# A change to a kernel

A Trainium2 kernel in Tile for eight cores. Each change is traced through the code before it is run; then its result is given, and at the end why.

## The inputs

From the reference program:

~~~python
D_MODEL = 1024
BATCH = 1
SEQ = 512
DEPTH = 2
CHUNK = 64
N_MEM = 256
HEAD_DIM = 64
A_HEADS = 6
A_WIDTH = A_HEADS * HEAD_DIM
A_DECAY_LORA = 32
A_ICLR_LORA = 32
A_VRES_LORA = 32
A_GATE_LORA = 64
A_GN_EPS = 64e-5
A_PROJ = 3 * A_WIDTH + A_DECAY_LORA + A_ICLR_LORA + A_GATE_LORA
B_HEADS = 6
B_WIDTH = B_HEADS * HEAD_DIM
B_PREV_CHUNKS = 8
B_BAND = (B_PREV_CHUNKS + 1) * CHUNK
REL_MAX = 256
N_REL = CHUNK - 1 + REL_MAX + 1
C_GROUPS = 4
C_GROUP_DIM = 64
C_WIDTH = C_GROUPS * C_GROUP_DIM
POOL_WINDOWS = (2, 4, 8, 16)
MIX_WIDTH = A_WIDTH + B_WIDTH + C_WIDTH
IN_PROJ = A_PROJ + 3 * B_WIDTH + C_WIDTH
X_HEADS = 4
X_HEAD_DIM = D_MODEL // X_HEADS
D_FF = 2816
RMS_EPS = 1e-6
NEG_INF = -1e30
kernel_name = "hybrid_rwkv7_chunkattn_pool_macaron"
~~~

The reference program's inputs, by name, type and shape, before any split over the cores:

~~~text
x: bfloat16 [1, 512, 1024]
mem: bfloat16 [1, 256, 1024]
norm_ffn1: bfloat16 [2, 1024]
ffn1_wi: bfloat16 [2, 1024, 5632]
ffn1_wo: bfloat16 [2, 2816, 1024]
norm_mix: bfloat16 [2, 1024]
w_in: bfloat16 [2, 1024, 2688]
w_out: bfloat16 [2, 1024, 1024]
a_mu: bfloat16 [2, 1280]
a_w0: bfloat16 [2, 384]
a_w_up: bfloat16 [2, 32, 384]
a_a0: bfloat16 [2, 384]
a_a_up: bfloat16 [2, 32, 384]
a_g_up: bfloat16 [2, 64, 384]
a_k_k: bfloat16 [2, 384]
a_k_a: bfloat16 [2, 384]
a_r_k: bfloat16 [2, 6, 64]
a_gn_g: bfloat16 [2, 384]
a_gn_b: bfloat16 [2, 384]
a_v0: bfloat16 [1, 384]
a_v_down: bfloat16 [1, 384, 32]
a_v_up: bfloat16 [1, 32, 384]
b_q_gain: bfloat16 [2, 64]
b_k_gain: bfloat16 [2, 64]
b_rel_bias: bfloat16 [2, 6, 320]
c_pool_w: bfloat16 [2, 4, 64, 64]
c_pool_scale: bfloat16 [2, 256]
norm_cross: bfloat16 [2, 1024]
norm_mem: bfloat16 [2, 1024]
x_wq: bfloat16 [2, 1024, 1024]
x_wkv: bfloat16 [2, 1024, 2048]
x_wo: bfloat16 [2, 1024, 1024]
x_q_gain: bfloat16 [2, 256]
x_k_gain: bfloat16 [2, 256]
norm_ffn2: bfloat16 [2, 1024]
ffn2_wi: bfloat16 [2, 1024, 5632]
ffn2_wo: bfloat16 [2, 2816, 1024]
~~~

## The kernel

This version passes the check below. Parts that the changes do not touch are left out, as marked.

~~~python
import numpy as np
import ml_dtypes
import concourse.bass as bass
from concourse import mybir
from concourse.kernels.custom_comms import mesh
BF = mybir.dt.bfloat16
H = mybir.dt.float16
FR = mybir.dt.float32r
F32 = mybir.dt.float32
I32 = mybir.dt.int32
ALU = mybir.AluOpType
ACT = mybir.ActivationFunctionType
AX = mybir.AxisListType.X
G8 = [list(range(8))]
W8 = ("core_a", "core_b", "hbm")
L, D, T, DFF = 2, 1024, 512, 2816
HT = 256
FS = DFF // 8
FJ = [(0, 128), (128, 128), (256, 96)]
EPS = 1e-6
GN_EPS = 64e-5
EM = float(np.exp(-0.5))
CS = 2.0 ** -5
def input_shard_spec():
    return {
        "ffn1_wo": (None, None, W8),
        "ffn2_wo": (None, None, W8),
        "w_out": (None, None, W8),
        "x_wo": (None, None, W8),
        "norm_mix": (None, W8),
        "norm_cross": (None, W8),
        "norm_ffn2": (None, W8),
        "x_wq": (None, None, ("core_a", "core_b")),
    }
# ... lines 35 to 57 left out
def _bands():
    i = np.arange(128)
    p, f = i[:, None], i[None, :]
    out = np.zeros((2, 128, 6, 128), np.float32)
    for c, wins in enumerate(((2, 4), (8, 16))):
        for g, win in enumerate(wins):
            inw = (p <= f) & (p > f - win)
            cnt = np.minimum(f + 1, win).astype(np.float32)
            out[c, :, 3 * g + 0] = inw / cnt - (p == f)
            out[c, :, 3 * g + 1] = inw / float(win) - (p == f)
            out[c, :, 3 * g + 2] = ((p - 128) > (f - win)) / float(win)
    return out.reshape(2, 128, 768).astype(np.float16)
def _relsel():
    x = np.arange(640)
    idx = np.clip(511 - x, -63, 256) + 63
    j = np.zeros((384, 640), np.float32)
    j[idx, x] = 1.0
    return j.astype(ml_dtypes.bfloat16)
def kernel(tc, ins, outs):
    nc = tc.nc
    V, S, G, PE, SY = nc.vector, nc.scalar, nc.gpsimd, nc.tensor, nc.sync
    pid = nc.s_assert_within(SY.snap(SY.partition_id()), 0, 7, skip_runtime_bounds_check_because='core index is in 0..7')
    s6 = nc.s_assert_within(SY.snap((pid + 2) >> 3), 0, 1, skip_runtime_bounds_check_because='core index is in 0..7')
    s7 = nc.s_assert_within(SY.snap((pid + 1) >> 3), 0, 1, skip_runtime_bounds_check_because='core index is in 0..7')
    hd = nc.s_assert_within(SY.snap(pid - s6 - s7), 0, 5, skip_runtime_bounds_check_because='core index is in 0..7')
    vcol = nc.s_assert_within(SY.snap(pid * 64 + s6 * 1280 + s7 * 64), 0, 2688 - 64 - 768, skip_runtime_bounds_check_because='core index is in 0..7')
    acol = nc.s_assert_within(SY.snap(pid * 64 + s6 * 64 + s7 * 64), 0, 2688 - 64 - 2048, skip_runtime_bounds_check_because='core index is in 0..7')
    cn, carr = _consts()
    cdram = nc.inline_tensor(carr, name="k_consts")
# ... lines 87 to 97 left out
    erev = nc.dram_tensor("k_erev", [L, 640], BF)
    import contextlib
    es = contextlib.ExitStack()
    with es:
        S.preload_act_table_set("exp_and_others")
# ... lines 103 to 111 left out
        def P(shape, dt, tag):
            return cp.tile(shape, dt, name=tag, tag=tag)
        ONE = set("mvg mvT mvd mdv nhd fsg oxb oot xsq xpr nst nhf nhl xqT nsq mk2 mt1 mav mkr fth mkn mbo myc mpts selL".split())
        def W(shape, dt, tag):
            return (w1 if tag in ONE else wk).tile(shape, dt, name=tag, tag=tag)
        def W3(shape, tag):
            return w3.tile(shape, FR, name=tag, tag=tag)
        def RX(shape, tag, dt=H):
            return rx.tile(shape, dt, name=tag, tag="rx")
        def W1(shape, tag, dt=H, name=None):
            return w1.tile(shape, dt, name=name or tag, tag=tag)
        def ps(pool, shape, dt=F32, tag="t"):
            return pool.tile(shape, dt, name=f"ps_{tag}", tag=tag)
        def acc():
            return ps(pacc, [128, 512], F32, "acc")
        def sm(shape=(128, 512), dt=F32):
            t = ps(psm, [128, 512] if dt == F32 else [128, 1024], dt, "sm" if dt == F32 else "sm")
            return t
        def rw():
            return ps(prw, [128, 512], F32, "rw")
        NF = cn.index("tot") + 1
# ... lines 133 to 140 left out
        CR = {n: conr[:, i * 128:(i + 1) * 128] for i, n in enumerate(cn[:NF])}
        C = {n: con[:, i * 128:(i + 1) * 128] for i, n in enumerate(cn[NF:])}
# ... lines 143 to 158 left out
        def wtile(key, shape):
            nm = key[0].replace("ffn1", "ffn").replace("ffn2", "ffn")
            pool, tag = (wp, nm) if nm in ("ffn_wi", "ffn_wo") else \
                (cp, nm)
            wt[key] = pool.tile(shape, BF, name="w_" + "_".join(map(str, key)), tag="w_" + tag)
            return wt[key]
        def q(fn):
            pend.append(fn)
        def dma(out, in_):
            return SY.dma_start(out=out, in_=in_)
        def load_wi(l, nm):
            t = wtile((nm + "_wi", l), [128, 8, 2 * FS])
            src = ins[nm + "_wi"][l].rearrange("(k p) f -> p k f", p=128)
            for k in range(0, 8, 4):
                for c in (0, 1):
                    q(lambda k=k, c=c: dma(t[:, k:k + 4, c * FS:(c + 1) * FS],
                                           src[:, k:k + 4, bass.ds(pid * FS + c * DFF, FS)]))
        def load_wo(l, nm):
            t = wtile((nm + "_wo", l), [128, 8, 3, 128])
            src = ins[nm + "_wo"][l].rearrange("(r h) c -> r (h c)", h=FS)
            for z in (0, 4):
                q(lambda z=z: dma(t[:, z:z + 4, 0:2, :].rearrange("p r j c -> p r (j c)"),
                                  src[z:z + 4, 0:256 * 128].rearrange("r (p x) -> p r x", x=256)))
            q(lambda: dma(t[0:96, :, 2, :], src[:, 256 * 128:].rearrange("r (p x) -> p r x", x=128)))
        def load_mix(l):
            t = wtile(("win", l), [128, 8, 512])
            src = ins["w_in"][l].rearrange("(k p) f -> p k f", p=128)
            cols = [(0, 64 * pid, 64), (64, 64 * pid + 384, 64),
                    (128, vcol + 768, 64), (192, 1152, 128),
                    (320, 64 * pid + 1280, 64), (384, 64 * pid + 1664, 64),
                    (448, acol + 2048, 64)]
            for o, c, n in cols:
                if isinstance(c, int):
                    q(lambda o=o, c=c, n=n: dma(t[:, :, o:o + n], src[:, :, c:c + n]))
                else:
                    q(lambda o=o, c=c, n=n: dma(t[:, :, o:o + n], src[:, :, bass.ds(c, n)]))
        def load_wout(l):
            t = wtile(("wout", l), [128, 8, 128])
            s = ins["w_out"][l]
            q(lambda: dma(t[0:64, 0:6, :], s[0:384].rearrange("(h p) c -> p h c", p=64)))
            q(lambda: dma(t[64:128, 0:6, :], s[384:768].rearrange("(h p) c -> p h c", p=64)))
            q(lambda: dma(t[:, 6:8, :], s[768:1024].rearrange("(h p) c -> p h c", p=128)))
        def load_kv(l):
            t = wtile(("xk", l), [128, 8, 256])
            src = ins["x_wkv"][l].rearrange("(k p) f -> p k f", p=128)
            q(lambda: dma(t[:], src[:, :, bass.ds((pid >> 1) * 256, 256)]))
            t2 = wtile(("xv", l), [128, 8, 128])
            q(lambda: dma(t2[:], src[:, :, bass.ds(pid * 128 + 1024, 128)]))
            t3 = wtile(("xo", l), [128, 8, 128])
            q(lambda: dma(t3[:], ins["x_wo"][l].rearrange("(k p) c -> p k c", p=128)))
        def load_q(l):
            t = wtile(("xq", l), [128, 8, 256])
            q(lambda: dma(t[:], ins["x_wq"][l].rearrange("(k p) c -> p k c", p=128)))
        plan = {}
        def place(keys):
            n = len(keys)
            for z, fn in enumerate(pend):
                plan.setdefault(keys[z * n // len(pend)], []).append(fn)
            pend.clear()
        def flush():
            for fn in pend:
                fn()
            pend.clear()
        def pump(key, inst):
            for fn in plan.pop(key, []):
                d = fn()
                tc.add_manual_dep(d.ins, inst.ins.name,
                                  mybir.DependencyInfo(mybir.DependencyClass.Sync, mybir.DependencyReason.DATA),
                                  reason="pace")
        SY.dma_start(out=grow[0:2, :], in_=ins["norm_ffn1"][:, bass.ds(pid * 128, 128)])
# ... lines 229 to 239 left out
        NV = 320 + 128 + 6 * 64 + 128
        NR = NV + 640
        row = cp.tile([2, NR], BF, name="row", tag="memT")
        def rowload(o, n, src):
            SY.dma_start(out=row[:, o:o + n], in_=src)
# ... lines 245 to 294 left out
        relj = cp.tile([128, 3, 640], BF, name="relj", tag="w_xq")
        dma(relj[:], rdram.rearrange("(k p) c -> p k c", p=128))
        memt = []
        def load_mem(t):
            if t == 0:
                memt.append(RX([128, 2, 1024], "memin", BF))
            return dma(memt[0][:, t, :], ins["mem"][0, t * 128:(t + 1) * 128, :])
        load_mix(0)
        q(lambda: dma(bands[:], bdram[bass.ds(s7, 1), :, :].rearrange("o p c -> (o p) c")))
        place([("in", 0, "ffn1", h, j) for h in range(2) for j in range(3)])
        for t in range(2):
            q(lambda t=t: load_mem(t))
        load_kv(0)
        load_wout(0)
        place([("pr", 0, 0, t) for t in range(2)] + [("lp", 0, 0, t) for t in range(2)])
        for l in range(L):
            load_wi(l, "ffn2")
            load_wo(l, "ffn2")
            load_q(l)
            place([("neu", l, 0, v) for v in range(5)] + [("pr", l, 1, t) for t in range(2)])
            if l == 0:
                load_mix(1)
                place([("neu", 0, 1, v) for v in range(5)])
                load_kv(1)
                load_wout(1)
                place([("x", 0, 0), ("x", 0, 1)])
                load_wi(1, "ffn1")
                place([("in", 0, "ffn2", 1, 2)])
                load_wo(1, "ffn1")
                place([("out", 0, "ffn2", 1)])
        gps = sm(dt=BF)
        PE.transpose(gps[:, 0:32], grow[0:32, :], ident[0:32, 0:32])
        gcol = P([128, 32], F32, "gcol")
        V.tensor_copy(out=gcol[:], in_=gps[:, 0:32])
        xr = [P([128, HT], F32, f"xr{h}") for h in range(2)]
        Sx = [P([128, HT], F32, f"Sx{h}") for h in range(2)]
        sinv = [P([128, 2], F32, f"sinv{h}") for h in range(2)]
        meaner = P([8, 2], FR, "meaner")
        V.tensor_scalar(out=meaner[:], in0=onesR[0:8, 0:2].bitcast(F32), scalar1=1.0 / D, scalar2=None, op0=ALU.mult)
        isel = P([128, 128], BF, "isel")
        V.tensor_scalar(out=isel[:], in0=ident, scalar1=seln[:, 0:1], scalar2=None, op0=ALU.mult)
        vb = {}
        def prep_params(l):
            sl = W([2, 128], BF, "selL")
            V.tensor_copy(out=sl[:], in_=ident[0:2, l:l + 1].to_broadcast([2, 128]))
            t = W1([128, NR], "A4", BF, "vbt")
            tk = P([128, 704], BF, f"vb{l}")
            o = 0
            while o < NR:
                n = min(512, NR - o)
                p = sm()
                PE.matmul(p[:, 0:n], lhsT=sl[:], rhs=row[:, o:o + n], start=True, stop=True)
                S.copy(out=t[:, o:o + n], in_=p[:, 0:n])
                o += n
                yield 0.5
            V.tensor_copy(out=tk[:, 0:320], in_=t[:, 0:320])
            V.tensor_copy(out=tk[:, 320:704], in_=t[:, 448:832])
            d = {"mu": tk[:, 0:320]}
            V.tensor_scalar(out=tk[:, 128:192], in0=t[:, 128:192], scalar1=seln[:, 0:1], scalar2=None, op0=ALU.mult)
            o = 448
            for nm in ("kk", "ka", "rk", "gng", "gnb", "v0"):
                d[nm] = tk[:, o - 128:o - 64]
                o += 64
            gk = P([128, 64], F32, f"gk{l}")
            V.scalar_tensor_tensor(out=gk[:], in0=t[:, o:o + 64], scalar=8.0, in1=t[:, o + 64:o + 128],
                                   op0=ALU.mult, op1=ALU.mult)
            d["gk"] = gk
            o += 128
            pwh = P([128, 128], H, f"pwh{l}")
            V.scalar_tensor_tensor(out=pwh[:], in0=pwa[:, l, :], scalar=seln[:, 1:2], in1=t[:, o:o + 128],
                                   op0=ALU.mult, op1=ALU.mult)
            pwb[l] = pwh
            o += 128
            gx = P([128, 256], F32, f"gx{l}")
            V.scalar_tensor_tensor(out=gx[:], in0=t[:, o:o + 256], scalar=16.0, in1=t[:, o + 256:o + 512],
                                   op0=ALU.mult, op1=ALU.mult)
            d["gx"] = gx
            hk = P([128, 64], BF, f"hk{l}")
            V.tensor_scalar(out=hk[:], in0=d["ka"], scalar1=0.5, scalar2=None, op0=ALU.mult)
            ok = P([128, 64], F32, f"ok{l}")
            V.tensor_scalar(out=ok[:], in0=d["ka"], scalar1=-0.5, scalar2=1.0, op0=ALU.mult, op1=ALU.add)
            d["hk"], d["ok"] = hk, ok
            b = P([128, 192], BF, f"bib{l}")
            V.memset(b[:], 0.0)
            V.tensor_copy(out=b[0:1, 0:128], in_=t[0:1, 320:448])
            V.tensor_scalar(out=upb[l][64:128, 128:192], in0=upb[l][64:128, 128:192], scalar1=0.5, scalar2=None,
                            op0=ALU.mult)
            V.tensor_copy(out=b[64:128, 128:192], in_=upb[l][64:128, 128:192])
            bib[l] = b
            rp = sm(dt=BF)
            PE.transpose(rp[:, 0:3], relc[:, l, :], ident[0:3, 0:3])
            rT = W([128, 4], BF, "relT")
            V.tensor_copy(out=rT[:, 0:3], in_=rp[:, 0:3])
            ev = W1([1, 640], "pm0", BF, "erv")
            for o, n in ((0, 320), (320, 320)):
                p = sm()
                for k in range(3):
                    PE.matmul(p[0:1, 0:n], lhsT=rT[:, k:k + 1], rhs=relj[:, k, o:o + n],
                              start=(k == 0), stop=(k == 2))
                V.tensor_copy(out=ev[0:1, o:o + n], in_=p[0:1, 0:n])
                yield 1.0
            SY.dma_start(out=erev[l:l + 1, :], in_=ev[:])
            ms = P([128, 512], BF, f"mst{l}")
            e0 = erev[l:l + 1, 0:512]
            G.memset(ms[64:128, 448:512], -1e30)
            SY.dma_start(out=ms[0:64, :], in_=bass.AP(e0.tensor, e0.offset, [[1, 64], [1, 512]]))
            SY.dma_start(out=ms[64:128, 0:448], in_=bass.AP(e0.tensor, e0.offset + 64, [[1, 64], [1, 448]]))
            d["mst"] = ms
            vb[l] = d
        kvx, flags = {}, set()
        stts = []
        for l in range(L):
            stts.append(None)
        def need(flag):
            while flag not in flags:
                yield None
        def exchange(out, in_, pat="R p f -> S p R f", stream=None, rearrange=False):
            f = mesh.tile_mesh_alltoall_device if rearrange else mesh.tile_mesh_allgather_device
            f(tc, out, in_, pat, replica_groups=G8, stream=stream)
        def rsq_ops(x, n, tag, np_=128, dst=None):
            out = x if dst is None else dst
            y = wk.tile([np_, n], F32, name="rsqy", tag="rsqy" + tag)
            t = wk.tile([np_, n], F32, name="rsqt", tag="rsqt" + tag)
            ops = [lambda: V.tensor_scalar(out=y[:].bitcast(I32), in0=x.bitcast(I32), scalar1=-0.5,
                                           scalar2=1597463007.0, op0=ALU.mult, op1=ALU.add)]
            for it in range(2):
                dst = out if it == 1 else y[:]
                ops.append(lambda: V.tensor_tensor(out=t[:], in0=y[:], in1=y[:], op=ALU.mult))
                ops.append(lambda: V.scalar_tensor_tensor(out=t[:], in0=t[:], scalar=-0.5, in1=x,
                                                          op0=ALU.mult, op1=ALU.mult))
                ops.append(lambda dst=dst: V.scalar_tensor_tensor(out=dst, in0=t[:], scalar=1.5, in1=y[:],
                                                                  op0=ALU.add, op1=ALU.mult))
            return ops
        def weave(a, b):
            for z in range(max(len(a), len(b))):
                if z < len(a):
                    a[z]()
                if z < len(b):
                    b[z]()
        def rsq(x, n, tag, np_=128):
            weave(rsq_ops(x, n, tag, np_), [])
        def spread(col, scalar2=None):
            dgt = W([128, 2, 128], FR, "ndg")
            V.tensor_scalar(out=dgt[:, 0, :], in0=ident, scalar1=col[:, 0:1], scalar2=None, op0=ALU.mult)
            S.activation(out=dgt[:, 1, :], in_=ident, func=ACT.Copy, scale=col[:, 1:2])
            rs = sm()
            PE.matmul(rs[:, 0:HT], lhsT=onesR, rhs=dgt[:].rearrange("p a b -> p (a b)"), start=True, stop=True)
            return rs
        def first_norm(h):
            v = W([128, 2], F32, "nxs")
            xb = xin[h]
            xs = RX([128, 2, 1024], f"xs{h}", H)
            for t in range(2):
                S.activation(out=xs[:, t, :], in_=xb[:, t, :], func=ACT.Square, accum_out=v[:, t:t + 1])
            V.tensor_scalar(out=v[:], in0=v[:], scalar1=1.0 / D, scalar2=EPS, op0=ALU.mult, op1=ALU.add)
            r = W([128, 2], F32, "nr_")
            weave(rsq_ops(v[:], 2, "n", dst=r[:]), [])
            V.tensor_scalar(out=xs[:, 0, :], in0=xb[:, 0, :], scalar1=r[:, 0:1], scalar2=None, op0=ALU.mult)
            S.activation(out=xs[:, 1, :], in_=xb[:, 1, :], func=ACT.Copy, scale=r[:, 1:2])
            ht = RX([128, 8, HT], "ht")
            for z in range(2):
                p = sm(dt=H)
                for t in range(2):
                    for k in range(4):
                        PE.transpose(p[:, k * HT + t * 128:k * HT + (t + 1) * 128],
                                     xs[:, t, (4 * z + k) * 128:(4 * z + k + 1) * 128], identH)
                if z == 0:
                    for k in range(4):
                        S.activation(out=ht[:, k, :], in_=p[:, k * HT:(k + 1) * HT], func=ACT.Copy,
                                     scale=gcol[:, 24 + k:25 + k])
                else:
                    V.tensor_tensor(out=ht[:, 4:8, :], in0=p[:].rearrange("p (k t) -> p k t", k=4),
                                    in1=gcol[:, 28:32].unsqueeze(2).to_broadcast([128, 4, HT]), op=ALU.mult)
            yield 3.0
            V.scalar_tensor_tensor(out=sinv[h][:], in0=v[:], scalar=1.0 / CS, in1=r[:], op0=ALU.mult, op1=ALU.mult)
            xp = sm(dt=BF)
            for t in range(2):
                PE.transpose(xp[:, t * 128:(t + 1) * 128], xown[:, 2 * h + t, :], ident)
            V.tensor_copy(out=xr[h][:], in_=xp[:, 0:HT])
            rs = spread(r)
            S.activation(out=Sx[h][:], in_=rs[:, 0:HT], func=ACT.Copy, scale=CS)
            return ht
        def norm_send(h, gi, kind):
            with tc.high_priority():
                hn = W([128, HT], H, "nhn")
                V.scalar_tensor_tensor(out=hn[:], in0=xr[h][:], scalar=gcol[:, gi:gi + 1], in1=Sx[h][:],
                                       op0=ALU.mult, op1=ALU.mult)
                if kind == "cross":
                    hd4 = W([128, 8, 128], H, "mE")
                    V.tensor_copy(out=hd4[:].rearrange("p (a b) f -> p a (b f)", a=4),
                                  in_=hn[:].unsqueeze(1).to_broadcast([128, 4, HT]))
                    ht = RX([128, 8, 128], "xht")
                    exchange(ht[:], hd4[:], "R p S f -> S p R f", stream=f"s{h}", rearrange=True)
                else:
                    ht = RX([128, 8, HT], "ht")
                    exchange(ht[:], hn[:], stream=f"s{h}")
                sq = W([128, HT], FR, "mbkt")
                S.activation(out=sq[:], in_=xr[h][:], func=ACT.Square)
                p = sm()
                PE.matmul(p[0:1, 0:HT], lhsT=onesR[:, 0:1], rhs=sq[:], start=True, stop=True)
                st = W([1, HT], FR, "nst")
                V.tensor_copy(out=st[:], in_=p[0:1, 0:HT])
                st8 = W([8, HT], FR, "nst8")
                exchange(st8[:], st[:], "R p f -> S (R p) f", stream=f"n{h}")
            yield 1.0
            with tc.high_priority():
                if kind == "lo":
                    hf = W([128, HT], F32, "fth")
                    V.scalar_tensor_tensor(out=hf[:], in0=xr[h][:], scalar=gcol[:, gi:gi + 1], in1=Sx[h][:],
                                           op0=ALU.mult, op1=ALU.mult)
                    hl = W([128, HT], H, "nhl")
                    V.tensor_tensor(out=hl[:], in0=hf[:], in1=hn[:], op=ALU.subtract)
                    htl = RX([128, 8, HT], "htl")
                    exchange(htl[:], hl[:], stream=f"l{h}")
            yield 3.0
            with tc.high_priority():
                pc = sm()
                for t in range(2):
                    PE.matmul(pc[:, 2 * t:2 * t + 2], lhsT=st8[:, t * 128:(t + 1) * 128], rhs=meaner[:], start=True, stop=True)
                v = W([128, 2], F32, "nxs")
                V.tensor_scalar(out=v[:], in0=pc[:, 0:4:2], scalar1=EPS, scalar2=None, op0=ALU.add)
                r = W([128, 2], F32, "nr_")
                weave(rsq_ops(v[:], 2, "n", dst=r[:]), [])
                f = W([128, 2], F32, "nf_")
                V.tensor_tensor(out=f[:], in0=r[:], in1=sinv[h][:], op=ALU.mult)
                if kind == "cross":
                    fe = W([128, 4], F32, "nfe")
                    V.tensor_tensor(out=fe[:, 0:2], in0=f[:], in1=seln[:, 2:4], op=ALU.mult)
                    V.tensor_tensor(out=fe[:, 2:3], in0=fe[:, 0:1], in1=fe[:, 1:2], op=ALU.add)
                    V.tensor_tensor(out=fe[:, 3:4], in0=fe[:, 2:3], in1=fe[:, 2:3], op=ALU.mult)
                    V.reciprocal(out=fe[:, 0:1], in_=fe[:, 3:4])
                    V.tensor_scalar(out=fe[:, 0:1], in0=fe[:, 0:1], scalar1=256 * EPS, scalar2=None, op0=ALU.mult)
                    return ht, fe
                if kind != "ffn":
                    return ht, (htl if kind == "lo" else None), f
                rs = spread(f)
                F = W([128, HT], F32, "nF")
                S.copy(out=F[:], in_=rs[:, 0:HT])
                V.scalar_tensor_tensor(out=sinv[h][:], in0=v[:], scalar=1.0 / CS, in1=r[:], op0=ALU.mult, op1=ALU.mult)
                V.scalar_tensor_tensor(out=Sx[h][:], in0=Sx[h][:], scalar=CS, in1=F[:], op0=ALU.mult, op1=ALU.mult)
            return ht, F
        def ffn_in(l, nm, h, ht, F):
            w = wt[(nm + "_wi", l)]
            hid = [RX([128, 8, HT], f"hid{j}") for j in range(3)]
            for j, (o, n) in enumerate(FJ):
                cs = slice(j, 256, 2) if j < 2 else slice(256, FS)
                pgu = acc()
                pg, pu = pgu[:, 0:HT], pgu[:, HT:2 * HT]
                for k in range(8):
                    PE.matmul(pg[0:n, 0:HT], lhsT=w[:, k, 0:FS][:, cs], rhs=ht[:, k, :], start=(k == 0), stop=(k == 7))
                for k in range(8):
                    PE.matmul(pu[0:n, 0:HT], lhsT=w[:, k, FS:2 * FS][:, cs], rhs=ht[:, k, :],
                              start=(k == 0), stop=(k == 7))
                if F is not None:
                    gt = W([128, HT], F32, "fgt")
                    V.tensor_tensor(out=gt[0:n], in0=pg[0:n, 0:HT], in1=F[0:n], op=ALU.mult)
                    gv = gt[0:n]
                else:
                    gv = pg[0:n, 0:HT]
                th = W([128, HT], F32, "fth")
                a = S.activation(out=th[0:n], in_=gv, func=ACT.Tanh, scale=0.5)
                sg = gt if F is not None else W([128, HT], F32, "fgt")
                V.scalar_tensor_tensor(out=sg[0:n], in0=th[0:n], scalar=1.0, in1=gv, op0=ALU.add, op1=ALU.mult)
                hh = W([128, HT], H, f"fhh{j}")
                V.scalar_tensor_tensor(out=hh[0:n], in0=sg[0:n], scalar=0.5 if F is None else 0.5 / CS,
                                       in1=pu[0:n, 0:HT], op0=ALU.mult, op1=ALU.mult)
                exchange(hid[j][0:n], hh[0:n, :], stream=f"h{j}{h}")
                pump(("in", l, nm, h, j), a)
                yield 1.9
            yield 3.0
            return hid
        def ffn_out(l, nm, h, hid, F):
            w = wt[(nm + "_wo", l)]
            po = acc()
            i = 0
            for j, (o, n) in enumerate(FJ):
                for r in range(8):
                    PE.matmul(po[:, 0:HT], lhsT=w[0:n, r, j, :], rhs=hid[j][0:n, r, :],
                              start=(i == 0), stop=(i == 23))
                    i += 1
            if F is None:
                a = V.scalar_tensor_tensor(out=xr[h][:], in0=po[:, 0:HT], scalar=0.5, in1=xr[h][:],
                                           op0=ALU.mult, op1=ALU.add)
            else:
                tp = W([128, HT], F32, "fgt")
                V.scalar_tensor_tensor(out=tp[:], in0=po[:, 0:HT], scalar=0.5 * CS, in1=F[:],
                                       op0=ALU.mult, op1=ALU.mult)
                a = V.tensor_tensor(out=xr[h][:], in0=tp[:], in1=xr[h][:], op=ALU.add)
            pump(("out", l, nm, h), a)
            yield 1.2
        mtl = []
        def mem_setup():
# ... lines 587 to 599 left out
            for z in range(4):
# ... lines 601 to 605 left out
                for l in range(L):
                    gc = gcol[:, 8 + 8 * l + 2 * z:10 + 8 * l + 2 * z]
                    if l == 0:
                        V.tensor_tensor(out=mtl[l][:, 2 * z:2 * z + 2, :],
                                        in0=p[:, 0:512].rearrange("p (k t) -> p k t", k=2),
                                        in1=gc.unsqueeze(2).to_broadcast([128, 2, HT]), op=ALU.mult)
                    else:
                        for k in range(2):
                            S.activation(out=mtl[l][:, 2 * z + k, :], in_=p[:, k * HT:(k + 1) * HT], func=ACT.Copy,
                                         scale=gc[:, k:k + 1])
                yield 1.0
        def mem_layer(l):
            mt = mtl[l]
            kf = w1.tile([128, 2, 256], FR, name="kf", tag="kf")
            vt = w1.tile([128, 256], H, name="vt", tag="vt")
# ... lines 621 to 627 left out
            for t in range(2):
# ... lines 629 to 632 left out
                sc = w1.tile([128, 256], BF, name="ksc", tag="ksc")
# ... lines 634 to 659 left out
        def cross(l, h, hf):
            ht, fe = hf
            while l not in kvx:
                yield None
            kT, vp = kvx[l]
            pq = acc()
            wq = wt[("xq", l)]
            for dt_ in range(2):
                for k in range(8):
                    PE.matmul(pq[:, dt_ * 128:(dt_ + 1) * 128], lhsT=wq[:, k, dt_ * 128:(dt_ + 1) * 128],
                              rhs=ht[:, k, :], start=(k == 0), stop=(k == 7))
            qT = W([128, 2, 128], FR, "mbkt")
            V.tensor_copy(out=qT[:], in_=pq[:, 0:256].rearrange("p (a b) -> p a b", a=2))
            sq = W([128, 2, 128], FR, "mdg")
            S.activation(out=sq[:], in_=pq[:, 0:256].rearrange("p (a b) -> p a b", a=2), func=ACT.Square)
            yield 2.2
            pss = sm()
            psc = sm()
            for dt_ in range(2):
                PE.matmul(psc[:, 0:256], lhsT=qT[:, dt_, :], rhs=kT[:, dt_, :], start=(dt_ == 0), stop=(dt_ == 1))
            for dt_ in range(2):
                PE.matmul(pss[:, 0:2], lhsT=sq[:, dt_, :], rhs=onesR[:, 0:2], start=(dt_ == 0), stop=(dt_ == 1))
            st = W([128, 4], F32, "xst")
            V.tensor_tensor(out=st[:, 0:1], in0=pss[:, 0:1], in1=fe[:, 0:1], op=ALU.add)
            rsq(st[:, 0:1], 1, "1")
            V.reduce_max(out=st[:, 1:2], in_=psc[:, 0:256], axis=AX)
            V.scalar_tensor_tensor(out=st[:, 2:3], in0=st[:, 1:2], scalar=-1.0, in1=st[:, 0:1],
                                   op0=ALU.mult, op1=ALU.mult)
            ex = W([128, 256], F32, "mbk")
            S.activation(out=ex[:], in_=psc[:, 0:256], func=ACT.Exp, scale=st[:, 0:1], bias=st[:, 2:3],
                         accum_out=st[:, 3:4])
            rd = W([128, 1], F32, "xrd")
            V.reciprocal(out=rd[:], in_=st[:, 3:4])
            pr = W([128, 256], H, "mlo")
            V.tensor_scalar(out=pr[:], in0=ex[:], scalar1=rd[:], scalar2=None, op0=ALU.mult)
            yield 3.0
            pt = sm(dt=H)
            for t in range(2):
                PE.transpose(pt[:, t * 128:(t + 1) * 128], pr[:, t * 128:(t + 1) * 128], identH)
            pT = W([128, 2, 128], H, "mpl")
            V.tensor_copy(out=pT[:], in_=pt[:, 0:256].rearrange("p (a b) -> p a b", a=2))
            pa = RX([128, 8, 2, 128], "xpa")
            exchange(pa[:].rearrange("p r a b -> p r (a b)"), pT[:].rearrange("p a b -> p (a b)"), stream=f"s{h}")
            yield 4.0
            po = acc()
            pav = pa[:].rearrange("p (h j) m t -> p h m j t", j=2)
            i = 0
            for hh in range(4):
                for t in range(2):
                    PE.matmul(po[:, 0:HT].rearrange("p (j t) -> p j t", j=2), lhsT=vp[:, 2 * hh + t, :],
                              rhs=pav[:, hh, t], start=(i == 0), stop=(i == 7))
                    i += 1
            a = V.tensor_tensor(out=xr[h][:], in0=po[:, 0:HT], in1=xr[h][:], op=ALU.add)
            pump(("x", l, h), a)
            yield 1.2
# ... lines 715 to 722 left out
        def bc(ap, n):
            return ap.unsqueeze(1).to_broadcast([128, n, ap.shape[-1]])
        def mixer(l, h, ht):
# ... lines 726 to 738 left out
            for t in range(2):
# ... lines 740 to 742 left out
                for k in range(8):
                    PE.matmul(pp[:], lhsT=ht[:, k, t * 128:(t + 1) * 128], rhs=w[:, k, :],
                              start=(k == 0), stop=(k == 7))
                if htl is not None:
                    for k in range(8):
                        PE.matmul(pp[:, 320:448], lhsT=htl[:, k, t * 128:(t + 1) * 128], rhs=w[:, k, 320:448],
                                  start=False, stop=(k == 7), skip_group_check=True)
                pm = stt["pm"][i]
                V.scalar_tensor_tensor(out=pm[:], in0=pp[:, 0:320], scalar=fc[:, t:t + 1], in1=d["mu"],
# ... lines 752 to 754 left out
            for t in range(2):
# ... lines 756 to 759 left out
                if i > 0:
                    PE.matmul(psh[:, 0:320], lhsT=CR["carry"], rhs=stt["pm"][i - 1][:], start=False, stop=True)
                S.activation(out=pr[:, t, :], in_=pp[:, 0:320], func=ACT.Copy, scale=fc[:, t:t + 1])
                a = V.tensor_tensor(out=pr[:, t, :], in0=pr[:, t, :].bitcast(F32), in1=psh[:, 0:320], op=ALU.add)
# ... lines 764 to 776 left out
            def att_qk(t):
                S.activation(out=qk[t][:, 0, :], in_=qk[t][:, 0, :], func=ACT.Copy,
                             scale=nr[:, 2 + 2 * t:3 + 2 * t])
                V.scalar_tensor_tensor(out=qk[t][:, 1, :], in0=qk[t][:, 1, :], scalar=nr[:, 3 + 2 * t:4 + 2 * t],
                                       in1=d["gk"][:], op0=ALU.mult, op1=ALU.mult)
            def att_tr(t):
                i = 2 * h + t
                tp = sm()
                PE.transpose(tp[0:64, 0:128], qk[t][:, 0, :], ident32)
                PE.transpose(tp[0:64, 128:256], qk[t][:, 1, :], ident32)
                S.copy(out=qTs[:, t, :], in_=tp[0:64, 0:128])
                S.copy(out=kT[:, i * 128:(i + 1) * 128], in_=tp[0:64, 128:256])
            def att_score(t):
                i = 2 * h + t
                nk = (i + 1) * 128
                sp = rw()
                PE.matmul(sp[:, 0:nk], lhsT=qTs[:, t, :], rhs=kT[:, 0:nk], start=True, stop=False)
                PE.matmul(sp[:, 0:nk], lhsT=C["anti"], rhs=d["mst"][:, 384 - 128 * i:512], start=False, stop=True)
                ax = W([128, 2], F32, "max_")
                V.tensor_reduce(out=ax[:, 0:1], in_=sp[:, 0:nk], axis=AX, op=ALU.max, negate=True)
                pe_ = W([128, 512], H, "mpe")
                S.activation(out=pe_[:, 0:nk], in_=sp[:, 0:nk], func=ACT.Exp, bias=ax[:, 0:1],
                             accum_out=ax[:, 1:2])
                return ax, pe_
# ... lines 801 to 851 left out
            for t in range(2):
                o = t * 192
                PE.matmul(zz[:, o:o + 192], lhsT=lo[:, t * 128:(t + 1) * 128], rhs=upb[l], start=True, stop=False)
                PE.matmul(zz[:, o:o + 192], lhsT=ones, rhs=bib[l][:], start=False, stop=True)
            zv = zz[:, 0:384].rearrange("p (a b) -> p a b", a=2)
            tz = W([128, 2, 128], F32, "mtz")
# ... lines 858 to 868 left out
            E = W([128, 2, 4, 64], F32, "mE")
# ... lines 870 to 887 left out
            weave(rsq_ops(nr[:], 6, "q"), [
                lambda: V.tensor_tensor(out=t1[:], in0=tz[:, :, 64:128], in1=bc(d["hk"][:], 2), op=ALU.mult),
                lambda: V.tensor_tensor(out=t2[:], in0=rr, in1=bc(d["rk"], 2), op=ALU.mult),
                lambda: V.tensor_tensor(out=t1[:], in0=t1[:], in1=bc(d["ok"][:], 2), op=ALU.add),
                lambda: V.tensor_tensor(out=rt[:], in0=rr, in1=E[:, :, 0, :], op=ALU.mult),
                lambda: V.tensor_tensor(out=bk[:, :, 1, :], in0=t1[:], in1=kk_, op=ALU.mult),
                lambda: V.tensor_tensor(out=t2[:], in0=t2[:], in1=bk[:, :, 1, :], op=ALU.mult),
                lambda: V.tensor_tensor(out=bkt[:, :, 1, :], in0=bk[:, :, 1, :], in1=En[:], op=ALU.mult),
            ])
            kn = W([128, 2, 64], F32, "mkn")
            V.tensor_tensor(out=kn[:], in0=kr[:], in1=nr[:, 0:2].unsqueeze(2).to_broadcast([128, 2, 64]), op=ALU.mult)
            X = W([128, 2, 128], FR, "mX")
# ... lines 900 to 921 left out
                S.copy(out=ts[:], in_=tp[0:64, 0:512])
                tT.append(ts)
            yield 1.0
            mk = stt["mask"]
            NM = W([128, 2, 2, 256], FR, "mNM")
            Lp = W3([128, 2, 2, 128], "mL")
            for t in range(2):
                p1 = sm()
                PE.matmul(p1[:, 0:256], lhsT=tT[t][:, 256:384], rhs=tT[t][:, 0:256], start=True, stop=True)
                PE.matmul(p1[:, 256:512], lhsT=tT[t][:, 384:512], rhs=tT[t][:, 0:256], start=True, stop=True)
                V.tensor_tensor(out=NM[:, t], in0=p1[:].rearrange("p (a b) -> p a b", a=2),
                                in1=bc(mk, 2), op=ALU.mult)
                p2 = sm()
                PE.matmul(p2[:, 0:128], lhsT=tT[t][:, 0:128], rhs=tT[t][:, 256:384], start=True, stop=True)
                a = V.tensor_tensor(out=Lp[:, t, 0, :], in0=p2[:, 0:128], in1=C["mL"], op=ALU.mult)
                pump(("lp", l, h, t), a)
            yield 1.5
            if l == 0:
                V.tensor_copy(out=vfirst[h][:], in_=vv)
            else:
                vg = sm()
                for t in range(2):
                    for r in range(8):
                        PE.matmul(vg[:, t * 64:(t + 1) * 64], lhsT=vda[:, r, t * 128:(t + 1) * 128], rhs=vup[:],
                                  start=(r == 0), stop=(r == 7))
                vgs = W([128, 2, 64], F32, "mvg")
                V.tensor_tensor(out=vgs[:], in0=vg[:, 0:128].rearrange("p (a b) -> p a b", a=2),
                                in1=bc(d["v0"], 2), op=ALU.add)
                S.activation(out=vgs[:], in_=vgs[:], func=ACT.Tanh, scale=0.5)
                dv = W([128, 2, 64], F32, "mdv")
                V.tensor_tensor(out=dv[:], in0=vfirst[h][:], in1=vv, op=ALU.subtract)
                V.scalar_tensor_tensor(out=dv[:], in0=vgs[:], scalar=1.0, in1=dv[:], op0=ALU.add, op1=ALU.mult)
                vn = W([128, 2, 64], FR, "mvn")
                V.scalar_tensor_tensor(out=vn[:], in0=dv[:], scalar=0.5, in1=vv, op0=ALU.mult, op1=ALU.add)
                vv = vn[:]
            pmv = sm()
            for t in range(2):
                PE.matmul(pmv[:, t * 64:(t + 1) * 64], lhsT=NM[:, t, 1, 0:128], rhs=vv[:, t, :], start=True, stop=True)
            V.tensor_copy(out=X[:, :, 64:128], in_=pmv[:, 0:128].rearrange("p (a b) -> p a b", a=2))
            Lc = [Lp[:, t, 0, :] for t in range(2)]
            LTc = [NM[:, t, 0, 0:128] for t in range(2)]
            px = rw()
            att = attention()
            PE.matmul(px[:, 0:256], lhsT=identR, rhs=X[:].rearrange("p a b -> p (a b)"), start=True, stop=True)
            if h == 1:
                yield from need(("kT", l))
            for lev in range(6):
                if lev < 5:
                    pl = sm()
                    plv = pl[:].rearrange("p (a c b) -> p a c b", a=2, c=2)
                    for t in range(2):
                        PE.matmul(plv[:, t, 0], lhsT=LTc[t], rhs=Lc[t], start=True, stop=True)
                    for t in range(2):
                        PE.matmul(plv[:, t, 1], lhsT=Lc[t], rhs=LTc[t], start=True, stop=True)
                    Ln = W3([128, 2, 2, 128], "mL")
                    S.copy(out=Ln[:, :, 0], in_=plv[:, :, 0])
                    a = V.tensor_copy(out=Ln[:, :, 1], in_=plv[:, :, 1])
                    pump(("neu", l, h, lev), a)
                for t in range(2):
                    PE.matmul(px[:, t * 128:t * 128 + 128], lhsT=LTc[t], rhs=X[:, t, :], start=False, stop=True,
                              skip_group_check=True)
                Xn = W([128, 2, 128], FR, "mX")
                S.copy(out=Xn[:], in_=px[:, 0:256].rearrange("p (a b) -> p a b", a=2))
                X = Xn
                if lev < 5:
                    Lc = [Ln[:, t, 0, :] for t in range(2)]
                    LTc = [Ln[:, t, 1, :] for t in range(2)]
                next(att, None)
                yield 1.5
            for _ in att:
                pass
            pq = sm()
            for t in range(2):
                o = t * 128
                PE.matmul(pq[0:64, o:o + 128], lhsT=X[:, t, 0:64], rhs=NM[:, t, 0, 128:256], start=True, stop=False)
                PE.matmul(pq[0:64, o:o + 128], lhsT=identR[0:64, 0:64], rhs=tT[t][:, 128:256], start=False, stop=True)
                PE.matmul(pq[0:64, 256 + o:256 + o + 128], lhsT=X[:, t, 0:64], rhs=bkb[:, t, 0], start=True, stop=False)
                PE.matmul(pq[0:64, 256 + o:256 + o + 128], lhsT=istackR, rhs=dg[:, t], start=False, stop=True)
            Qm = Qmh[h]
            QG = W([64, 256], FR, "mQG")
            S.copy(out=QG[:], in_=pq[0:64, 256:512])
            for c in range(2):
                S.copy(out=Qm[:, :, c, 64 * c:64 * c + 64],
                       in_=pq[0:64, 0:256].rearrange("p (t c b) -> p t c b", t=2, c=2)[:, :, c, :])
            yield 1.0
            if h == 1:
                yield from need(("scan", l))
            pys = []
            for t in range(2):
                yo = px[:, 256 + 64 * t:320 + 64 * t]
                pys.append(yo)
                for c in range(2):
                    ci = 4 * h + 2 * t + c
                    pS = sm()
                    PE.matmul(pS[0:64, 0:64], lhsT=bkb[:, t, 0, c, :], rhs=X[:, t, 64:128], start=True, stop=False)
                    PE.matmul(pS[0:64, 0:64], lhsT=bkb[:, t, 1, c, :], rhs=vv[:, t, :], start=False, stop=(ci == 0))
                    if ci > 0:
                        PE.matmul(pS[0:64, 0:64], lhsT=QG[:, t * 128 + c * 64:t * 128 + c * 64 + 64],
                                  rhs=Sst[:, ci % 3, :], start=False, stop=True)
                    V.tensor_copy(out=Sst[:, (ci + 1) % 3, :], in_=pS[0:64, 0:64])
                    yield 0.5
                PE.matmul(yo, lhsT=NM[:, t, 0, 128:256], rhs=X[:, t, 64:128], start=True, stop=False)
                PE.matmul(yo, lhsT=NM[:, t, 1, 128:256], rhs=vv[:, t, :], start=False, stop=False)
                for c in range(2):
                    ci = 4 * h + 2 * t + c
                    if ci == 0:
                        continue
                    PE.matmul(yo, lhsT=Qm[:, t, c, :], rhs=Sst[:, ci % 3, :], start=False, stop=(c == 1))
            if h == 0:
                flags.add(("scan", l))
            yield 0.5
            mn = W([128, 2], F32, "mmn")
            vr = W([128, 2], F32, "mvr")
            yc = W([128, 2, 64], F32, "myc")
            y2 = W([128, 64], BF, "mk2")
            bo = W([128, 2, 64], F32, "mbo")
            V.reduce_sum(out=bn[:], in_=t2[:], axis=AX)
            for t in range(2):
                S.activation(out=yc[:, t, :], in_=pys[t], func=ACT.Copy, accum_out=mn[:, t:t + 1])
            V.tensor_scalar(out=mn[:], in0=mn[:], scalar1=-1.0 / 64, scalar2=None, op0=ALU.mult)
            for t in range(2):
                S.activation(out=y2[:], in_=yc[:, t, :], func=ACT.Square, bias=mn[:, t:t + 1],
                             accum_out=vr[:, t:t + 1])
            V.tensor_scalar(out=vr[:], in0=vr[:], scalar1=1.0 / 64, scalar2=GN_EPS, op0=ALU.mult, op1=ALU.add)
            weave(rsq_ops(vr[:], 2, "n"), [
                lambda: V.tensor_tensor(out=bo[:], in0=vv, in1=bn[:].unsqueeze(2).to_broadcast([128, 2, 64]),
                                        op=ALU.mult),
                lambda: V.tensor_tensor(out=bo[:], in0=bo[:], in1=bc(d["gnb"], 2), op=ALU.add),
                lambda: V.tensor_tensor(out=bo[:], in0=bo[:], in1=gS[:], op=ALU.mult),
                lambda: V.tensor_tensor(out=gS[:], in0=gS[:], in1=bc(d["gng"], 2), op=ALU.mult),
            ])
            for t in range(2):
                V.tensor_scalar(out=yc[:, t, :], in0=yc[:, t, :], scalar1=mn[:, t:t + 1], scalar2=vr[:, t:t + 1],
                                op0=ALU.add, op1=ALU.mult)
            V.tensor_tensor(out=yc[:], in0=yc[:], in1=gS[:], op=ALU.mult)
            V.tensor_tensor(out=yab[:, :, 0:64], in0=yc[:], in1=bo[:], op=ALU.add)
            yield 3.0
            pp2 = sm()
            for t in range(2):
                i = 2 * h + t
                for g in range(2):
                    o = pp2[64 * g:64 * g + 64, t * 128:(t + 1) * 128]
                    bo_ = 3 * g + (0 if i == 0 else 1)
                    PE.matmul(o, lhsT=vraw[:, i, 64 * g:64 * g + 64], rhs=bands[:, bo_ * 128:(bo_ + 1) * 128],
                              start=True, stop=(i == 0))
                    if i > 0:
                        PE.matmul(o, lhsT=vraw[:, i - 1, 64 * g:64 * g + 64],
                                  rhs=bands[:, (3 * g + 2) * 128:(3 * g + 3) * 128], start=False, stop=True)
            pl_ = W([128, 256], H, "mpl")
            S.copy(out=pl_[:], in_=pp2[:, 0:256])
            pyT = sm()
            for t in range(2):
                o = t * 128
                PE.matmul(pyT[:, o:o + 128], lhsT=yab[:, t, :], rhs=isel[:], start=True, stop=False)
                PE.matmul(pyT[:, o:o + 128], lhsT=pwb[l][:], rhs=pl_[:, o:o + 128], start=False, stop=True)
            yT = W([128, 256], H, "myT")
            S.copy(out=yT[:], in_=pyT[:, 0:256])
            ya = RX([128, 8, HT], "mya")
            exchange(ya[:], yT[:], stream=f"y{h}")
            yield 4.0
            pz = acc()
            for r in range(8):
                PE.matmul(pz[:, 0:HT], lhsT=wt[("wout", l)][:, r, :], rhs=ya[:, r, :], start=(r == 0), stop=(r == 7))
            V.tensor_tensor(out=xr[h][:], in0=pz[:, 0:HT], in1=xr[h][:], op=ALU.add)
            yield 1.2
        mask = con[:, (cn.index("mLT") - NF) * 128:(cn.index("mLT") - NF + 2) * 128]
        def background():
            for l in range(L):
                yield from prep_params(l)
                flags.add(("par", l))
            yield from need(("inp", 0))
            yield from mem_setup()
            yield from mem_layer(0)
            yield from need(("ffn1", 1))
            yield from mem_layer(1)
        def half(h):
            ht = yield from first_norm(h)
            F = None
            for l in range(L):
                hid = yield from ffn_in(l, "ffn1", h, ht, F)
                if h == 1:
                    flags.add(("ffn1", l))
                yield from ffn_out(l, "ffn1", h, hid, F)
                mh = yield from norm_send(h, 2 + l, "lo" if l == 0 else "mix")
                yield from need(("par", l))
                if h == 0:
                    stts[l] = {"vraw": w1.tile([128, 4, 128], H, name="vraw", tag="vraw"),
                               "kT": w1.tile([64, 512], F32, name="akT", tag="akT"),
                               "pm": [w1.tile([128, 320], FR, name=f"pm{z}", tag=f"pm{z}") for z in range(4)],
                               "mask": mask}
                yield from mixer(l, h, mh)
                xh = yield from norm_send(h, 4 + l, "cross")
                yield from cross(l, h, xh)
                fh, F = yield from norm_send(h, 6 + l, "ffn")
                hid = yield from ffn_in(l, "ffn2", h, fh, F)
                yield from ffn_out(l, "ffn2", h, hid, F)
                if l + 1 < L:
                    ht, F = yield from norm_send(h, l + 1, "ffn")
            yield from store(h)
        def store(h):
            xb = W([128, HT], BF, "mpl")
            V.tensor_copy(out=xb[:], in_=xr[h][:])
            p = sm(dt=BF)
            for t in range(2):
                PE.transpose(p[:, t * 128:(t + 1) * 128], xb[:, t * 128:(t + 1) * 128], ident)
            ot = W([128, 256], BF, "myT")
            S.copy(out=ot[:], in_=p[:, 0:256])
            oa = RX([128, 8, 2, 128], "ooa", BF)
            exchange(oa[:].rearrange("p r t f -> p r (t f)"), ot[:], stream=f"s{h}")
            yield 4.0
            for t in range(2):
                SY.dma_start(out=outs[0][0, h * 256 + t * 128:h * 256 + (t + 1) * 128, :].rearrange(
                    "p (r f) -> p r f", r=8), in_=oa[:, :, t, :])
        ET = mybir.EngineType
        if True:
            live = [[0.0, half(0)], [5.0, half(1)], [14.0, background()]]
            while live:
                cur = min(live, key=lambda x: x[0])
                try:
                    c = next(cur[1])
                except StopIteration:
                    live.remove(cur)
                    continue
                if c is None:
                    cur[0] = min([x[0] for x in live if x is not cur]) + 0.01
                else:
                    cur[0] += c
        assert not plan, list(plan)
~~~

## The check

Each version is built for the chip and then run in the instruction-level simulator with its race detector on. The run must end, and the outputs must be finite and agree with the reference within bounds. A version can fail by a data race, a semaphore race, a deadlock, NaN or inf, wrong values, a read of memory that it has not written, or a refusal by the build. The simulator fills memory that was never written with NaN and refuses most reads of bytes that still belong to an earlier tile. Tile gives a tile its slot at its first write; tiles of one tag take their slots in the order in which the code first writes them, while other ready work may be reordered; a deadlock over slots is found when the kernel is built. The race detector takes semaphore waits and drains, with what follows from them, as order. Queue order serves between TensorE's matmuls and transposes, except in the row-tile case below; on another engine it does not order a compute instruction's write after an earlier compute instruction's read, whatever the distance. It also counts as data races, when nothing orders them, two engines on one PSUM bank and 32-partition quadrant, reads included; two matmuls from different row tiles of one tiling mode into one bank and quadrant; and two Pool instructions in which different Q7 cores both read or both write the same 16 partitions, the cores being counted from each operand's start partition. A wait on an engine's compute instruction covers its earlier compute instructions. Most reads of SBUF or PSUM bytes last written under another tensor's name are refused, padding included.

## Change 1, to the kernel above

~~~diff
--- before.py
+++ after.py
@@ -1134,7 +1134,7 @@
                     "p (r f) -> p r f", r=8), in_=oa[:, :, t, :])
         ET = mybir.EngineType
         if True:
-            live = [[0.0, half(0)], [5.0, half(1)], [14.0, background()]]
+            live = [[0.0, half(0)], [22.0, half(1)], [14.0, background()]]
             while live:
                 cur = min(live, key=lambda x: x[0])
                 try:
~~~

### Trace

1. The diff has one hunk. In `live`, the start key of `half(1)` goes from 5.0 to 22.0; `half(0)` stays at 0.0 and `background()` at 14.0. No shape, tag, bank, semaphore or index is edited. What moves is the order in which the three generators emit code, and with it when each `pump` key fires.

2. Emission rule: the entry with the smallest key runs next, a numeric yield is added to its key, and a `None` sets it just above the smallest other key. `half(0)` runs `first_norm` (3.0). `ffn_in` then emits j=0 at 3.0, j=1 at 4.9 and j=2 at 6.8, then adds 1.9 and 3.0 and ends at 11.7. `ffn_out` adds 1.2 (12.9), and `norm_send` adds 1.0 and 3.0 (16.9). Next comes `need(("par", 0))`.

3. Does that need delay `half(0)` for long? `background` starts at 14.0. `NV` = 320+128+384+128 = 960 and `NR` = 1600, so the row loop takes four trips (512, 512, 512, 64) at 0.5 each, reaching 16.0. Two more yields of 1.0 reach 18.0, where the flag is set. `half(0)` polls at 16.9, 17.01 and 18.01, then leaves. It enters `mixer(0, 0, mh)` at about 18.01, before and after the change alike.

4. `half(1)` before the change: `first_norm` at 5.0, then `ffn_in` layer 0 at 8.0, 9.9 and 11.8. After the change: first segment at 22.0, then `ffn_in` at 25.0, 26.9 and 28.8. Nothing printed pulls it forward; its key is only taken once it is smallest.

5. Which DMAs hang on those trips? `load_mix(0)` queues seven column loads and `bands` is the eighth. They are placed over six keys, `("in", 0, "ffn1", h, j)` with h outer. With n=6 and eight entries, `keys[z * n // len(pend)]` gives indices 0,0,1,2,3,3,4,5. Entries 0 to 3 (columns 0:64, 64:128, 128:192, 192:320) go to h=0. Entries 4, 5, 6 (columns 320:384, 384:448, 448:512) and entry 7 (`bands`) go to h=1, on j=0, 0, 1, 2.

6. Who reads those columns first? The mixer of h=0 runs `PE.matmul(pp[:], lhsT=ht[...], rhs=w[:, k, :], ...)`, all 512 columns, for t=0 and k=0..7. The `htl` product reads `w[:, k, 320:448]`. The setting of `w` is in left-out lines, but the 512-wide tile of layer 0 is the one `load_mix(0)` fills. Is there any other writer? None is printed: `wtile` only declares it, and `pump` issues each DMA when its key is met.

7. Before the change the loads are emitted at 8.0 to 11.8, ahead of 18.01, so the reader takes them as earlier writes. After it, the reader comes at about 18.01 and the writes at 25.0 to 28.8. Left-out yields ahead of this matmul would have to bridge seven units or more; the printed lines show none. Tile's dependencies follow traced order, so the late DMA becomes a write after a read. It is also tied to half 1's Tanh by `add_manual_dep`. The matmul therefore reads columns 320:512 of `win` with no write before it.

8. Does the same pattern recur? `load_wi(1, "ffn1")` fires at `("in", 0, "ffn2", 1, 2)` and `load_wo(1, "ffn1")` at `("out", 0, "ffn2", 1)`. From its own j=2, `half(0)` needs 1.9+3.0+1.2+1.0+3.0 = 10.1 until it reads `ffn1_wi` of layer 1. The old lag after step 3 was 21.9−18.01 = 3.89; the new one is 38.9−18.01 = 20.89. `cross` may shorten it by waiting on `kvx`, whose timing is partly left out, but 20.89 is far above 10.1. This is a second read ahead of its load.

9. Could flags deadlock the generators? `kT` and `scan` are awaited only by h=1, and h=0 sets `scan`; `ffn1` is set by h=1, which depends on h=0 for nothing circular. The generator loop itself closes. Slot pressure on `rx` cannot be totalled, since pool sizes are left out, so a build-time slot cycle stays possible but unshown.

10. Forecast: the earliest certain fault is half 0's layer-0 projection reading `win` columns 320:512 never written at that point; the layer-1 `ffn1_wi` read follows. NaN would be the consequence of that unwritten read, so the read itself ranks first, with a slot deadlock as the lesser alternative.

Verdict before the run: it reads memory that it has not written, or goes out of bounds (chance of passing: 3 in 100).

### Result

The version read memory that it had not written, or went out of bounds.

~~~text
concourse.bass_interp.WorkerFailure: Worker process crashed during simulation: 1 (exit code 1), 2 (exit code 1), 3 (exit code 1), 4 (exit code 1), 5 (exit code 1), 6 (exit code 1), 7 (exit code 1)
Worker 1 raised RuntimeError: Attempt to read data for sbuf tensor w_win_0_196 (id: 26) accessed memory that's partially uninitialized
(The other workers' errors are in this exception's `raised`, and on stderr.)
~~~

## Why change 1 failed

Another version passed the same check. Against the failing version:

~~~diff
--- before.py
+++ after.py
@@ -402,6 +402,7 @@
             d["mst"] = ms
             vb[l] = d
         kvx, flags = {}, set()
+        urgent = [False, False, False]
         stts = []
         for l in range(L):
             stts.append(None)
@@ -1029,6 +1030,7 @@
                     PE.matmul(yo, lhsT=Qm[:, t, c, :], rhs=Sst[:, ci % 3, :], start=False, stop=(c == 1))
             if h == 0:
                 flags.add(("scan", l))
+            urgent[h] = True
             yield 0.5
             mn = W([128, 2], F32, "mmn")
             vr = W([128, 2], F32, "mvr")
@@ -1112,6 +1114,7 @@
                 yield from mixer(l, h, mh)
                 xh = yield from norm_send(h, 4 + l, "cross")
                 yield from cross(l, h, xh)
+                urgent[h] = False
                 fh, F = yield from norm_send(h, 6 + l, "ffn")
                 hid = yield from ffn_in(l, "ffn2", h, fh, F)
                 yield from ffn_out(l, "ffn2", h, hid, F)
@@ -1132,18 +1135,17 @@
             for t in range(2):
                 SY.dma_start(out=outs[0][0, h * 256 + t * 128:h * 256 + (t + 1) * 128, :].rearrange(
                     "p (r f) -> p r f", r=8), in_=oa[:, :, t, :])
-        ET = mybir.EngineType
-        if True:
-            live = [[0.0, half(0)], [22.0, half(1)], [14.0, background()]]
-            while live:
-                cur = min(live, key=lambda x: x[0])
-                try:
+        live = [[0.0, half(0), 0], [5.0, half(1), 1], [14.0, background(), 2]]
+        while live:
+            cur = min(live, key=lambda x: x[0])
+            try:
+                with tc.high_priority() if urgent[cur[2]] else contextlib.nullcontext():
                     c = next(cur[1])
-                except StopIteration:
-                    live.remove(cur)
-                    continue
-                if c is None:
-                    cur[0] = min([x[0] for x in live if x is not cur]) + 0.01
-                else:
-                    cur[0] += c
+            except StopIteration:
+                live.remove(cur)
+                continue
+            if c is None:
+                cur[0] = min([x[0] for x in live if x is not cur]) + 0.01
+            else:
+                cur[0] += c
         assert not plan, list(plan)
~~~

The message names `w_win_0`, partially uninitialized. `load_mix(0)` queues seven column loads plus `bands`, and `place` spreads the eight over six `("in", 0, "ffn1", h, j)` keys at indices 0,0,1,2,3,3,4,5. Columns 320:512 therefore hang on `half(1)`: 320:384 and 384:448 on j=0, 448:512 on j=1.

A pumped DMA exists only once `pump` calls `fn()`. With start key 22.0 those calls come at 25.0 and 26.9. `half(0)` enters `mixer` at 18.01, where `rhs=w[:, k, :]` reads all 512 columns, and the printed yields leave seven units to spare. Likely this matmul is the read reported; the message names no instruction, and some lines near it are left out. Traced before those loads, it has no write of columns 320:512 to depend on, and they become later writes. The rule comes from the code: the generator keys decide emission order, and dependencies follow the traced order.

The repair's `[5.0, half(1), 1]` puts those loads at 8.0 and 9.9 again, before 18.01. That cures it; the `urgent` priority does not touch this order. The same `place` keys stand in the first passing kernel, protected there by 5.0.

A chip would be harmed (not run): by the code, the projection would multiply whatever bytes lay in those columns, and nothing makes it wait for the loads.

The trace in hindsight. The forecast was right. Steps 5 to 7 decided it: eight loads over six keys, columns 320:512 on the other half, the read at 18.01 against loads from 25.0. Recounting gives the same indices, the same 18.01, and 8.0 and 9.9 for the old weight loads. Step 7 relied on left-out lines for `w` and for further yields; the message settles that doubt. Step 8's "This is a second read ahead of its load" was a guess: `cross` waits for `kvx`, and what releases `("inp", 0)` and fills `kvx` is left out, so half 0 may be held back. The run stopped earlier and does not show it; the passing version does not make that read ahead of its load. Step 9's slot doubt did not come true: a deadlock over slots is found when the kernel is built, and this version got as far as the simulator.

To carry over. When a change shifts the start key of one interleaved generator, list every DMA pumped from that generator and check that it is still emitted before the first reader in the other generators.
